# Reordering of the Q, U and ZC stages: gate-norm statistics, head sums, token mixing and rotary steps moved between products on PE, ACT and DVE

A Trainium2 kernel in raw Bass, reviewed for correctness before it was run.

## The reference

~~~python
import jax, jax.numpy as jnp
from jax import lax
import numpy as np
D_MODEL = 1024
BATCH = 1
SEQ = 1024
DEPTH = 2
CHUNK = 64
BRANCH_WIDTH = D_MODEL // 2
N_BRANCHES = 4
HEAD_DIM = 64
N_Q_HEADS = BRANCH_WIDTH // HEAD_DIM
N_KV_HEADS = 2
Q_PER_KV = N_Q_HEADS // N_KV_HEADS
KV_WIDTH = N_KV_HEADS * HEAD_DIM
WINDOW = 128
WINDOW_CHUNKS = WINDOW // CHUNK
ROPE_THETA = 10000.0
POOL_WINDOWS = (2, 4, 8, 16)
N_POOL_GROUPS = len(POOL_WINDOWS)
POOL_GROUP = BRANCH_WIDTH // N_POOL_GROUPS
SGU_CHUNK = 128
N_SGU_GROUPS = 4
SGU_GROUP = BRANCH_WIDTH // N_SGU_GROUPS
CONV_WIDTH = 31
EPS = 1e-6
_SIZES = (
    BRANCH_WIDTH, KV_WIDTH, KV_WIDTH, BRANCH_WIDTH,
    BRANCH_WIDTH, BRANCH_WIDTH,
    BRANCH_WIDTH, BRANCH_WIDTH, BRANCH_WIDTH,
    BRANCH_WIDTH, BRANCH_WIDTH, BRANCH_WIDTH,
    N_BRANCHES * D_MODEL,
)
IN_WIDTH = int(sum(_SIZES))
SPLIT_POINTS = tuple(int(v) for v in np.cumsum(_SIZES)[:-1])
kernel_name = "hybrid_parallel_gated_streaming_block"
def rms_norm(x, g):
    xf = x.astype(jnp.float32)
    y = xf * lax.rsqrt(jnp.mean(xf * xf, axis=-1, keepdims=True) + EPS)
    return (y * g.astype(jnp.float32)).astype(x.dtype)
def layer_norm(x, g, b):
    xf = x.astype(jnp.float32)
    mu = jnp.mean(xf, axis=-1, keepdims=True)
    xc = xf - mu
    y = xc * lax.rsqrt(jnp.mean(xc * xc, axis=-1, keepdims=True) + EPS)
    return (y * g.astype(jnp.float32) + b.astype(jnp.float32)).astype(x.dtype)
def rope_tables(seq):
    pos = jnp.arange(seq, dtype=jnp.float32)
    inv = 1.0 / (ROPE_THETA ** (jnp.arange(0, HEAD_DIM, 2, dtype=jnp.float32) / HEAD_DIM))
    ang = pos[:, None] * inv[None, :]
    return jnp.cos(ang), jnp.sin(ang)
def apply_rope(x, cos, sin):
    xf = x.astype(jnp.float32)
    x1, x2 = jnp.split(xf, 2, axis=-1)
    c = cos[None, :, None, :]
    s = sin[None, :, None, :]
    return jnp.concatenate([x1 * c - x2 * s, x2 * c + x1 * s], axis=-1).astype(x.dtype)
def window_attention(q, k, v, sinks):
    B, S = q.shape[0], q.shape[1]
    nc = S // CHUNK
    qb = q.reshape(B, nc, CHUNK, N_KV_HEADS, Q_PER_KV, HEAD_DIM)
    pad = ((0, 0), ((WINDOW_CHUNKS - 1) * CHUNK, 0), (0, 0), (0, 0))
    kp = jnp.pad(k, pad).reshape(B, nc + WINDOW_CHUNKS - 1, CHUNK, N_KV_HEADS, HEAD_DIM)
    vp = jnp.pad(v, pad).reshape(B, nc + WINDOW_CHUNKS - 1, CHUNK, N_KV_HEADS, HEAD_DIM)
    kb = jnp.concatenate([kp[:, i:i + nc] for i in range(WINDOW_CHUNKS)], axis=2)
    vb = jnp.concatenate([vp[:, i:i + nc] for i in range(WINDOW_CHUNKS)], axis=2)
    scale = HEAD_DIM ** -0.5
    s = jnp.einsum('bcqhgd,bckhd->bchgqk', qb, kb,
                   preferred_element_type=jnp.float32) * scale
    key_chunk = (jnp.arange(nc)[:, None] - (WINDOW_CHUNKS - 1)
                 + (jnp.arange(WINDOW) // CHUNK)[None, :])
    valid = key_chunk >= 0
    s = jnp.where(valid[None, :, None, None, None, :], s, -jnp.inf)
    sink = sinks.astype(jnp.float32).reshape(N_KV_HEADS, Q_PER_KV)[None, None, :, :, None, None]
    m = jnp.maximum(jnp.max(s, axis=-1, keepdims=True), sink)
    p = jnp.exp(s - m)
    p = p / (jnp.sum(p, axis=-1, keepdims=True) + jnp.exp(sink - m))
    o = jnp.einsum('bchgqk,bckhd->bcqhgd', p.astype(vb.dtype), vb)
    return o.reshape(B, S, N_Q_HEADS * HEAD_DIM)
def multiscale_pool(p, w_mix, scale):
    B, S, C = p.shape
    pf = p.astype(jnp.float32)
    cs = jnp.cumsum(pf, axis=1)
    t = jnp.arange(1, S + 1, dtype=jnp.float32)
    outs = []
    for gi, w in enumerate(POOL_WINDOWS):
        lo, hi = gi * POOL_GROUP, (gi + 1) * POOL_GROUP
        c = cs[..., lo:hi]
        lag = jnp.pad(c, ((0, 0), (w, 0), (0, 0)))[:, :S]
        mean = (c - lag) / jnp.minimum(t, float(w))[None, :, None]
        outs.append(mean - pf[..., lo:hi])
    pooled = jnp.stack(outs, axis=2).astype(p.dtype)
    mixed = jnp.einsum('bsgc,gcd->bsgd', pooled, w_mix).reshape(B, S, C)
    return mixed * scale
def spatial_gating(u, v, ln_g, ln_b, w_s, b_s):
    B, S, C = u.shape
    v = layer_norm(v, ln_g, ln_b)
    n = S // SGU_CHUNK
    vb = v.reshape(B, n, SGU_CHUNK, N_SGU_GROUPS, SGU_GROUP)
    blk = jnp.arange(SGU_CHUNK) // CHUNK
    mask = blk[None, :] <= blk[:, None]
    w = jnp.where(mask[None], w_s, jnp.zeros_like(w_s))
    mixed = jnp.einsum('gij,bnjgc->bnigc', w, vb) + b_s.T[None, None, :, :, None]
    return u * mixed.reshape(B, S, C)
def conformer_conv(a, b, conv_w, conv_b, ln_g, ln_b):
    h = a * jax.nn.sigmoid(b)
    C = h.shape[-1]
    h = lax.conv_general_dilated(h, conv_w[:, None, :].astype(h.dtype), window_strides=(1,),
                                 padding=[(CONV_WIDTH - 1, 0)],
                                 dimension_numbers=('NWC', 'WIO', 'NWC'),
                                 feature_group_count=C) + conv_b
    h = layer_norm(h, ln_g, ln_b)
    return jax.nn.silu(h)
def hybrid_layer(x, cos, sin, norm_g, w_in, q_norm_g, k_norm_g, attn_sinks, pool_mix, pool_scale,
                 sgu_ln_g, sgu_ln_b, sgu_w, sgu_b, conv_w, conv_b, conv_ln_g, conv_ln_b,
                 w_branch, w_out):
    B, S, D = x.shape
    h = rms_norm(x, norm_g)
    proj = h @ w_in
    (q, k, v, z_a, p_in, z_b, u, v_sgu, z_c, glu_a, glu_b, z_d,
     merge) = jnp.split(proj, SPLIT_POINTS, axis=-1)
    q = apply_rope(rms_norm(q.reshape(B, S, N_Q_HEADS, HEAD_DIM), q_norm_g), cos, sin)
    k = apply_rope(rms_norm(k.reshape(B, S, N_KV_HEADS, HEAD_DIM), k_norm_g), cos, sin)
    v = v.reshape(B, S, N_KV_HEADS, HEAD_DIM)
    o_a = window_attention(q, k, v, attn_sinks)
    o_b = multiscale_pool(p_in, pool_mix, pool_scale)
    o_c = spatial_gating(u, v_sgu, sgu_ln_g, sgu_ln_b, sgu_w, sgu_b)
    o_d = conformer_conv(glu_a, glu_b, conv_w, conv_b, conv_ln_g, conv_ln_b)
    branches = jnp.stack([o_a * jax.nn.silu(z_a), o_b * jax.nn.silu(z_b),
                          o_c * jax.nn.silu(z_c), o_d * jax.nn.silu(z_d)], axis=2)
    branch_out = jnp.einsum('bsnw,nwd->bsnd', branches, w_branch)
    gates = jax.nn.sigmoid(merge.reshape(B, S, N_BRANCHES, D))
    mixed = jnp.sum(gates * branch_out, axis=2)
    return x + mixed @ w_out
def setup_inputs(seed: int = 0) -> dict:
    key = jax.random.key(seed)
    ks = jax.random.split(key, 20)
    f32 = jnp.float32
    nrm = lambda k, shape, s: jax.random.normal(k, shape, f32) * s
    L, W = DEPTH, BRANCH_WIDTH
    return {
        "x": nrm(ks[0], (BATCH, SEQ, D_MODEL), 1.0),
        "norm_g": 1.0 + nrm(ks[1], (L, D_MODEL), 0.05),
        "w_in": nrm(ks[2], (L, D_MODEL, IN_WIDTH), D_MODEL ** -0.5),
        "q_norm_g": 1.0 + nrm(ks[3], (L, HEAD_DIM), 0.05),
        "k_norm_g": 1.0 + nrm(ks[4], (L, HEAD_DIM), 0.05),
        "attn_sinks": nrm(ks[5], (L, N_Q_HEADS), 0.5),
        "pool_mix": nrm(ks[6], (L, N_POOL_GROUPS, POOL_GROUP, POOL_GROUP), POOL_GROUP ** -0.5),
        "pool_scale": 1.0 + nrm(ks[7], (L, W), 0.1),
        "sgu_ln_g": 1.0 + nrm(ks[8], (L, W), 0.05),
        "sgu_ln_b": nrm(ks[9], (L, W), 0.02),
        "sgu_w": nrm(ks[10], (L, N_SGU_GROUPS, SGU_CHUNK, SGU_CHUNK), SGU_CHUNK ** -0.5),
        "sgu_b": 1.0 + nrm(ks[11], (L, N_SGU_GROUPS, SGU_CHUNK), 0.1),
        "conv_w": nrm(ks[12], (L, CONV_WIDTH, W), CONV_WIDTH ** -0.5),
        "conv_b": nrm(ks[13], (L, W), 0.02),
        "conv_ln_g": 1.0 + nrm(ks[14], (L, W), 0.05),
        "conv_ln_b": nrm(ks[15], (L, W), 0.02),
        "w_branch": nrm(ks[16], (L, N_BRANCHES, W, D_MODEL), W ** -0.5),
        "w_out": nrm(ks[17], (L, D_MODEL, D_MODEL), D_MODEL ** -0.5),
    }
def reference(x, norm_g, w_in, q_norm_g, k_norm_g, attn_sinks, pool_mix, pool_scale,
              sgu_ln_g, sgu_ln_b, sgu_w, sgu_b, conv_w, conv_b, conv_ln_g, conv_ln_b,
              w_branch, w_out):
    cos, sin = rope_tables(x.shape[1])
    h = x
    for l in range(DEPTH):
        h = hybrid_layer(h, cos, sin, norm_g[l], w_in[l], q_norm_g[l], k_norm_g[l], attn_sinks[l],
                         pool_mix[l], pool_scale[l], sgu_ln_g[l], sgu_ln_b[l], sgu_w[l], sgu_b[l],
                         conv_w[l], conv_b[l], conv_ln_g[l], conv_ln_b[l], w_branch[l], w_out[l])
    return h
_drawn_inputs = setup_inputs
def setup_inputs(seed=0):
    import zlib
    import numpy as np
    out = dict(_drawn_inputs(seed))
    spreads = {}
    factors = {'q_norm_g': 8.0,
     'k_norm_g': 8.0,
     'attn_sinks': 8.0,
     'sgu_ln_g': 3.358,
     'sgu_ln_b': 7.84,
     'conv_b': 5.627,
     'conv_ln_g': 3.896,
     'conv_ln_b': 8.0}
    for name, (base, spread) in spreads.items():
        noise = np.random.default_rng([zlib.crc32(name.encode()), seed]).standard_normal(out[name].shape)
        drawn = base * np.exp(spread * noise) if base else spread * noise
        out[name] = __import__('jax').numpy.asarray(drawn.astype(out[name].dtype))
    for name, factor in factors.items():
        out[name] = (out[name] * factor).astype(out[name].dtype)
    return out
~~~

## The kernel before

This version passed the check below.

Parts that the change does not touch are left out, as marked.

~~~python
from contextlib import ExitStack
import concourse.bass as bass
from concourse import mybir
from concourse.alu_op_type import AluOpType as ALU
F32 = mybir.dt.float32
F32R = mybir.dt.float32r
ACT = mybir.ActivationFunctionType
AX = mybir.AxisListType
P = 128
LAYERS = 2
D = 1024
SEQ = 1024
W = 512
HD = 64
CHUNK = 64
NCHUNK = SEQ // CHUNK
KT = D // P
WT = W // P
TT = SEQ // P
HALF = 512
TAPS = 31
PADC = TAPS + 1
SW = PADC + SEQ
POOL_W = (2, 4, 8, 16)
POOL_PAD = 16
PW = POOL_PAD + SEQ
EPS = 1e-6
SCALE = HD ** -0.5
NEG = -1e30
UK = 4
UW = UK * P
RAWS = 6
SLOTS = 4
WARMUP = 18
C_G = 0
C_CW = C_G + KT
C_CB = C_CW + WT * TAPS
C_CLG = C_CB + WT
C_CLB = C_CLG + WT
C_PS = C_CLB + WT
C_SG = C_PS + WT
C_SB = C_SG + WT
C_SINK = C_SB + WT
C_QL = C_SINK + 8
C_QH = C_QL + 1
C_KA = C_QH + 1
C_KB = C_KA + 1
C_N = C_KB + 1
R_BS, R_N = 0, W
MAXS, NMAX, SDIFF, PSUM_, ESINK, DEN, RDEN = range(7)
PLAIN = (("VS", 8), ("KV", 4))
STAGES = (("Q", 2), ("U", 2), ("ZC", 2), ("MC", 4), ("GLU", 4), ("ZA", 2), ("MA", 4), ("P", 2), ("ZB", 2), ("MB", 4),
          ("ZD", 2), ("MD", 4), ("O", 4))
MERGES = ("MC", "MA", "MB", "MD")
GATES = ("ZC", "ZA", "ZB", "ZD")
PROD = ("p1", "p6", "p5", "p7", "p2", "p3", "p4")
BLOCKS = ("B11", "B12", "B22", "B21")
BANK_OF = {"p1": "a", "p6": "b", "p5": "c", "p7": "d", "p2": "a", "p3": "c", "p4": "d",
           "B11": "b", "B12": "a", "B22": "c", "B21": "d"}
TAKEN_BEFORE = {"p1": 0, "p6": 0, "p5": 0, "p7": 0, "p2": 1, "p3": 1, "p4": 1,
                "B11": 1, "B12": 2, "B22": 2, "B21": 2}
TAKES = {"U": (2, 2, 2, 2), "GLU": (2, 1, 3, 3), "P": (2, 1, 2, 2), "Q": (2, 1, 2, 2), "O": (2, 2, 2, 2)}
TAKES.update({st: (3, 2, 3, 3) for st in MERGES}, **{st: (2, 2, 3, 3) for st in GATES})
SQUASHED = {"U": 0, "Q": 0, "P": 0, "GLU": 1, "O": 0}
SQUASHED.update({st: 3 for st in MERGES}, **{st: 4 for st in GATES})
FIRST_OUT = ("w11", "w21", "w12", "w22")
FIRST_BANK = {(0, 0): "b", (0, 1): "a", (1, 0): "d", (1, 1): "c"}
# ... lines 68 to 114 left out
UNIT, FORM, STEP, LAST, FREED, BANK, BANK_N, SQ, SQ_N, SUM, SUM_N = schedule()
UNITS, FORMS, STEPS = len(UNIT), len(FORM), len(STEP)
CONV_GLU, CONV_ZA, CONV_MA, CONV_P, CONV_ZB = 10, 6, 16, 6, 2
def hybrid_block(nc, x, wstream, cols, rows, sgu_wt, pool_mix, rope, ident_in, edge_in, x_rows, out):
    ctx = ExitStack()
    with ctx:
# ... lines 121 to 130 left out
        def sem(name):
            return ctx.enter_context(nc.semaphore(name))
# ... lines 133 to 136 left out
        X_SLOT = {(0, 0): S_F6, (0, 1): S_F5, (1, 0): S_F7, (1, 1): S_B21}
        OPERAND = {"p1": S_B11, "p6": S_F6, "p5": S_F5, "p2": S_B21, "p7": S_F7, "p3": S_B22, "p4": S_F4}
# ... lines 139 to 147 left out
        XQ = {(0, 0): x11, (0, 1): x12, (1, 0): x21, (1, 1): x22}
# ... lines 149 to 223 left out
        acc = ctx.enter_context(nc.psum_tensor("acc", [P, 2, SEQ], F32))
        aux = ctx.enter_context(nc.psum_tensor("aux", [P, 2, SEQ], F32))
        BANK_AP = dict(a=acc[:, 0, 0:HALF], b=acc[:, 0, HALF:SEQ], c=acc[:, 1, 0:HALF], d=acc[:, 1, HALF:SEQ])
        qd = nc.dram_tensor("qd", (P, WT, SEQ), F32).ap()
        rd = nc.dram_tensor("rd", (LAYERS, TT, P), F32).ap()
        od = nc.dram_tensor("od", (TT, P, W), F32).ap()
        md = nc.dram_tensor("md", (KT, 2, P, HALF), F32).ap()
# ... lines 231 to 326 left out
        ROWS_AT = ((), (0, 1, 2), (3, 4, 5), (6, 7), (), (), (), ())
        def x_turn(L, k, t):
            return 2 * KT * L + 2 * k + 1 - t
        X_DONE = [(0, 0), (0, 1), (1, 0), (1, 1)]
        for i in range(1, 4):
            X_DONE += [(2 * i + 1, 1), (2 * i, 0), (2 * i, 1), (2 * i + 1, 0)]
        X_BANK = {**FIRST_BANK, (3, 1): "b"}
# ... lines 334 to 344 left out
        FORM_SRC = {"B11": (x11, S_B11), "B22": (x22, S_B22), "B21": (x21, S_B21), "F5": (x11, S_F5),
                    "F7": (x12, S_F7), "F6": (x22, S_F6), "F4": (x21, S_F4)}
        HIGHS = (("B11", 0), ("B11", 1), ("B22", 0), ("B22", 1), ("F6", 0), ("F6", 1), ("F5", 0), ("F5", 1),
                 ("F7", 0), ("B21", 0), ("F7", 1), ("B21", 1), ("F4", 0), ("F4", 1))
        RESTS = HIGHS
        MADE = [(q, n) for q in ("F5", "F6", "F4") for n in range(2)]
        NEEDS = {"p1": "B11", "p6": "F6", "p5": "F5", "p7": "F7", "p2": "B21", "p3": "B22", "p4": "F4"}
        QK_A = [kraw, qlo[0], qlo[1]]
        QK_B = [kt, qhi[0], qhi[1]]
        QK_AT = (None, ("Q", 0), ("Q", 1))
# ... lines 355 to 379 left out
        FOLDED = ("w11", "w21", "w22", "w12")
# ... lines 381 to 388 left out
        PLACE = {"B11": (0, 0), "B12": (0, 1), "B22": (1, 1), "B21": (1, 0)}
# ... lines 390 to 395 left out
        MIX_SLOT = {"B11": S_B11, "B12": S_B12, "B21": S_B21, "B22": S_B22,
                    "F5": S_F5, "F7": S_F7, "F6": S_F6, "F4": S_F4}
        MIX_HI = [("B11", d) for d in range(4)] + [("F5", d) for d in range(4)]
# ... lines 399 to 401 left out
        MIX_REST = [("B11", d) for d in range(4)] + [("F5", 0), ("F5", 1), ("B21", 0), ("B21", 1)]
# ... lines 403 to 405 left out
        MIX_FORMS = [(q, d) for q in ("F5", "F7", "F6", "F4") for d in range(4)]
        MIX_COUNT = len(MIX_HI)
# ... lines 408 to 562 left out
        def _(pool):
# ... lines 564 to 598 left out
            for L in range(LAYERS):
# ... lines 600 to 605 left out
                for st, n in STAGES:
                    for i in range(n):
# ... lines 608 to 612 left out
                        first, second = wsum[:, 0, :], wsum[:, 1, :]
                        pool.wait_ge(lo_made, split(L, st, i, "p1") - 1)
                        add(first, w21, w22, sums_made)
                        w11 = loaded(L, st, i, "w11")
# ... lines 617 to 628 left out
                        w12 = loaded(L, st, i, "w12")
                        pool.wait_ge(lo_made, split(L, st, i, "p5"))
                        add(first, second, w12, sums_made)
                        if before:
# ... lines 633 to 641 left out
        def _(pe):
            def three(dst, hi, lo, slot, kt0, first, last, cols=slice(0, HALF), resumed=False, half=None):
# ... lines 644 to 651 left out
                return mm
            def pair(L, st, i, between=None):
                between = between or {}
                for q in PROD + (blocks(st, i) if st in MERGES else ()):
# ... lines 656 to 661 left out
                    if (st, i) == ("Q", 0):
                        pe.wait_ge(form_ready, form_n(L, RESTS, NEEDS[q], 0))
                        def half(q=q):
                            pe.wait_ge(form_ready, form_n(L, RESTS, NEEDS[q], 1))
                        pe.wait_ge(vs_taken, 8 * L + (6 if bank in "ab" else 8))
                    if (st, i) == ("O", 1) and q in ("p6", "p5", "p7", "p4"):
                        pe.wait_ge(mix_ready, mix_n(L, {"p6": "F6", "p5": "F5", "p7": "F7", "p4": "F4"}[q], 3))
                    pe.wait_ge(lo_made, split(L, st, i, name))
                    pe.wait_ge(taken[bank], bank_n(L, bank, (st, i), TAKEN_BEFORE[q]))
# ... lines 671 to 706 left out
            def keys_values(L):
                for k in range(4):
                    pe.wait_ge(lo_made, split(L, "KV", k))
                    slot = (L * FORMS + FORM["KV", k]) % SLOTS
                    for tile in range(TT):
                        if k == 0 and tile % 4 == 0:
                            pe.wait_ge(vs_taken, 8 * L + 2 + tile // 2)
                        for e in range(2):
                            kx = 2 * k + e
# ... lines 716 to 736 left out
            def turn_k(L):
# ... lines 738 to 741 left out
                mm.then_inc(turned, 1)
            def sgu_mix(L, groups):
                if groups[0] == 0:
                    pe.wait_ge(vs_ready, 2 * TT * L + TT)
# ... lines 746 to 750 left out
                for g in groups:
# ... lines 752 to 754 left out
                    mm.then_inc(sgu_mixed, 1)
            def head_sums(L, n):
                pe.wait_ge(qk_low, 3 * L + n + 1)
                if n:
# ... lines 759 to 829 left out
            def first_out(L):
                for q in FIRST_OUT:
                    half, tile = {"w11": (0, 0), "w21": (0, 1), "w12": (1, 0), "w22": (1, 1)}[q]
                    pe.wait_ge(lo_made, split(L, "O", 0, q))
                    slot = (L * FORMS + FORM["O", 0, q]) % SLOTS
                    for t in range(2):
                        operand = ("B11", "B12") if half == 0 else ("B21", "B22")
                        if tile == 0:
                            pe.wait_ge(mix_ready, mix_n(L, operand[t], 3))
                        bank = FIRST_BANK[tile, t]
                        if half == 0:
                            pe.wait_ge(taken[bank], bank_n(L, bank, ("O", 0)))
                        s = MIX_SLOT[operand[t]]
                        three(BANK_AP[bank], fhi[s], flo[s], slot, 0, half == 0, half == 1).then_inc(step_done, 1)
            pe.wait_ge(consts_made, 1)
            for _ in range(WARMUP):
                nc.tensor.matmul(acc[:, 1, 0:P], ones, ones, start=True, stop=True)
            for L in range(LAYERS):
                token_major(L)
                keys_values(L)
                pair(L, "Q", 0, {"p3": lambda L=L: turn_k(L), "p4": lambda L=L: row_sums(L)})
                pair(L, "Q", 1, {"p1": lambda L=L: head_sums(L, 0), "p2": lambda L=L: sgu_mix(L, (0, 1)),
                                 "p4": lambda L=L: head_sums(L, 1)})
                pair(L, "U", 0)
                pair(L, "U", 1, {"p2": lambda L=L: sgu_mix(L, (2, 3)), "p4": lambda L=L: head_sums(L, 2)})
                for i in range(2):
                    pair(L, "ZC", i)
                for i in range(4):
                    def before_first(L=L, i=i):
                        if i:
                            weigh_values(L, 2 * i - 1)
                        scores(L, 2 * i)
                    def before_last(L=L, i=i):
                        weigh_values(L, 2 * i)
                        scores(L, 2 * i + 1)
                    pair(L, "MC", i, {"p1": before_first,
                                      "p2": lambda L=L, i=i: turn_probs(L, 2 * i),
                                      "p4": before_last,
                                      "B22": lambda L=L, i=i: turn_probs(L, 2 * i + 1)})
                for i in range(4):
                    pair(L, "GLU", i, {"p1": lambda L=L: weigh_values(L, 7)} if i == 0 else None)
                for i in range(2):
                    pair(L, "ZA", i)
                for i in range(3):
                    pair(L, "MA", i)
                pair(L, "MA", 3, {"p4": lambda L=L: fold(L, 0, ("w11", "w21")),
                                  "B11": lambda L=L: fold(L, 0, ("w22", "w12"))})
                pair(L, "P", 0, {"p7": lambda L=L: fold(L, 1, ("w11", "w21")),
                                 "p2": lambda L=L: fold(L, 1, ("w22", "w12"))})
                pair(L, "P", 1)
                for i in range(2):
                    pair(L, "ZB", i)
                for i in range(4):
                    between = {1: {"B12": lambda L=L: conv_mean(L)}, 2: {"B22": lambda L=L: conv_var(L)}}
# ... lines 884 to 892 left out
        def _(act):
            def copy(dst, src):
                return nc.scalar.activation(dst, src, ACT.Copy)
            def high(f):
# ... lines 897 to 904 left out
                if name in ("p6", "p5", "p7", "p3"):
                    act.wait_ge(sums_made, sum_n(L, key[0], key[1], {"p5": 1, "p6": 2, "p7": 3, "p3": 4}[name]))
                    if name == "p7":
                        src = raw[:, (L * UNITS + UNIT[key[0], key[1], "w21"]) % RAWS, :]
# ... lines 909 to 921 left out
            FORM_KEY = {n: key for key, n in FORM.items()}
# ... lines 923 to 953 left out
            def take_vs(L, tile):
                src = (acc, aux)[tile // 4][:, tile % 4 // 2, :].rearrange("p (t g c) -> p t g c", t=2, g=WT)
                for e in range(2):
                    copy(vs[e][:, :, tile:tile + 2, :].rearrange("p g t c -> p t g c"), src[:, :, 2 * e:2 * e + 2, :]
                         ).then_inc(vs_taken, 1)
            def form_rounded(L, *parts):
                for q, n in parts:
                    src, slot = FORM_SRC[q]
# ... lines 962 to 975 left out
            def begin_pair(L, st, i, after=None):
                act.wait_ge(step_done, stepped(L, st, i, "p1"))
                copy(xs_of(st, i), BANK_AP["a"]).then_inc(taken["a"], 1)
                for q in ("p1", "p6", "p5"):
# ... lines 980 to 1006 left out
            def take_folded(L, i, names):
                for q in names:
# ... lines 1009 to 1012 left out
                    copy(raw[:, u % RAWS, :], aux[:, 0, at:at + HALF]).then_inc(folded, 1)
            def gate_pair(L, st, i, src, after=None):
                begin_pair(L, st, i, after)
                squash(L, st, i, "C22", ACT.Silu)
# ... lines 1017 to 1031 left out
            def merge_pair(L, st, i, after=None):
# ... lines 1033 to 1057 left out
                next_high(L, st, i, "bB")
            def branch_c(j):
                return oc[:, j, :]
            def branch_d(j):
                return conv[:, j, PADC:SW]
            def normal_vs(L, e, tiles):
                act.wait_ge(vs_scales, L + 1)
                for t in tiles:
                    nc.scalar.activation(vs[e][:, :, t, :], vs[e][:, :, t, :], ACT.Identity, bias=shift[:, t:t + 1],
                                         scale=rstd[:, 1, t:t + 1]).then_inc(vs_ready, 1)
            def load_rope(L):
                act.wait_ge(sgu_mixed, 4 * L + 2)
                act.dma_start(cost[:], rope[0]).then_inc(rope_loaded, 16)
                act.dma_start(sint[:], rope[1]).then_inc(rope_loaded, 16)
            def swap_k(L):
                act.wait_ge(qk_summed, 3 * L + 1)
                for r in range(4):
                    act.dma_start(kt[r * 32:(r + 1) * 32, :], kraw[(r ^ 1) * 32:((r ^ 1) + 1) * 32, :]
                                  ).then_inc(swapped, 16)
            def take_kv(L, c):
                act.wait_ge(rms_turned, 16 * (L + 1))
                act.wait_ge(step_done, stepped(L, "KV", 3))
                for t in range(TT):
                    nc.scalar.activation((krow, vt)[c][:, t, :], kv_bank(t)[:, c * P:(c + 1) * P], ACT.Copy,
                                         scale=rms[:, t:t + 1]).then_inc(kv_taken, 1)
            def take_turned_k(L):
                act.wait_ge(turned, L + 1)
                copy(kraw[:], aux[:, 0, :]).then_inc(k_copied, 1)
            def square_a(L, n):
                if n:
                    st, i = QK_AT[n]
# ... lines 1089 to 1094 left out
                else:
                    act.wait_ge(form_ready, form_n(L, RESTS, "F4", 1))
                nc.scalar.activation(tmp[n][:], QK_A[n][:], ACT.Square).then_inc(qk_squared, 1)
            def square_b(L, n):
                st, i = QK_AT[n]
                act.wait_ge(taken["d"], bank_n(L, "d", (st, i), 2))
# ... lines 1101 to 1103 left out
                nc.scalar.activation(sqs[:], QK_B[n][:], ACT.Square).then_inc(qk_squared, 1)
            def square_high(L, n):
                if n:
                    act.wait_ge(qk_added, 2 * L + n)
                else:
                    act.wait_ge(qk_squared, 5 * L + 1)
                copy(sqh[n][:], tmp[n][:]).then_inc(qk_high, 1)
            def inverse_root(L, n):
                act.wait_ge(qk_summed, 3 * L + n + 1)
                nc.scalar.activation(aux[:, n % 2, :], aux[:, n % 2, :], ACT.Ln, bias=epst[:], scale=1.0 / HD
# ... lines 1114 to 1138 left out
            SLOT_LEFT = {"B11": "p1", "F5": "p5", "B12": "p4", "B21": "p2", "B22": "p3", "F7": "p7", "F6": "p6"}
# ... lines 1140 to 1174 left out
            for L in range(LAYERS):
# ... lines 1176 to 1199 left out
                next_high(L, "VS", 7)
                form_rounded(L, ("B22", 0), ("B22", 1))
                next_high(L, "KV", 0)
                form_rounded(L, ("F6", 0), ("F6", 1), ("F5", 0), ("F5", 1))
                next_high(L, "KV", 1)
                form_rounded(L, ("F7", 0), ("B21", 0))
                next_high(L, "KV", 2)
                form_rounded(L, ("F7", 1), ("B21", 1))
                next_high(L, "KV", 3)
                take_kv(L, 0)
                def plain_pair(st, i, first=None, after=None):
                    begin_pair(L, st, i, after)
                    for q in ("p7", "p2", "p3", "p4"):
                        if q == "p2" and first:
                            act.wait_ge(step_done, stepped(L, st, i, "p2"))
                            first()
                        next_high(L, st, i, q)
                        if after and q in after:
                            after[q]()
                def first_of(dst):
                    return lambda: copy(dst[:, 0:HALF], BANK_AP["a"]).then_inc(taken["a"], 1)
                def sgu_scales():
                    act.wait_ge(sgu_var, L + 1)
                    nc.scalar.activation(rstd[:, 0, :], mv[:, :, 1], ACT.Sqrt, bias=epst[:]).then_inc(sgu_root, 1)
                plain_pair("Q", 0, first_of(qlo[0]), {
                    "p1": lambda: take_kv(L, 1), "p6": lambda: form_rounded(L, ("F4", 0), ("F4", 1)),
                    "p2": lambda: (take_turned_k(L), square_a(L, 0), square_high(L, 0)),
                    "p3": sgu_scales, "p4": lambda: normal_vs(L, 0, range(TT))})
                plain_pair("Q", 1, first_of(qlo[1]), {
                    "p1": lambda: (square_a(L, 1), square_b(L, 1), inverse_root(L, 0)),
                    "p6": lambda: swap_k(L), "p5": lambda: square_high(L, 1),
                    "p7": lambda: load_rope(L), "p2": lambda: normal_vs(L, 1, range(TT)),
                    "p3": lambda: inverse_root(L, 1)})
                plain_pair("U", 0, None, {"p6": lambda: square_a(L, 2), "p5": lambda: square_b(L, 2)})
                plain_pair("U", 1, None, {"p1": lambda: square_high(L, 2),                                           "p3": lambda: inverse_root(L, 2)})
                gate_pair(L, "ZC", 0, branch_c)
                gate_pair(L, "ZC", 1, branch_c, {"p6": lambda L=L: stage_keys(L, 0)})
                for i in range(4):
                    merge_pair(L, "MC", i, {"p1": lambda L=L, i=i: exps(L, 2 * i),
                                            "c21": lambda L=L, i=i: exps(L, 2 * i + 1)})
                for i in range(4):
                    begin_pair(L, "GLU", i)
                    next_high(L, "GLU", i, "p7")
                    squash_first(L, "GLU", i, ACT.Sigmoid)
                    next_high(L, "GLU", i, "p2")
                    squash(L, "GLU", i, "C12", ACT.Sigmoid)
                    next_high(L, "GLU", i, "p3")
                    next_high(L, "GLU", i, "p4")
                for i in range(2):
                    gate_pair(L, "ZA", i, branch_c)
                for i in range(3):
                    merge_pair(L, "MA", i)
                merge_pair(L, "MA", 3, {"p3": lambda L=L: take_folded(L, 0, ("w11", "w21")),
                                        "C21": lambda L=L: take_folded(L, 0, ("w22", "w12"))})
                for i in range(2):
                    def first(i=i):
                        copy(pt[tile_of("P", i, 0)][:, POOL_PAD:POOL_PAD + HALF], BANK_AP["a"]).then_inc(taken["a"], 1)
                    plain_pair("P", i, first, None if i else {
                        "p5": lambda L=L: take_folded(L, 1, ("w11", "w21")),
                        "p7": lambda L=L: take_folded(L, 1, ("w22", "w12"))})
                for i in range(2):
                    gate_pair(L, "ZB", i, branch_c)
                def squares(js):
                    for j in js:
# ... lines 1264 to 1351 left out
        def _(dve):
# ... lines 1353 to 1399 left out
            def add_squares(L, n):
                dve.wait_ge(qk_squared, 5 * L + 2 * n + 1)
                add(tmp[n][:], tmp[n][:], sqs[:]).then_inc(qk_added, 1)
            def square_low(L, n):
                dve.wait_ge(qk_high, 3 * L + n + 1)
                sub(tmp_r[n][:], tmp[n][:], sqh[n][:].bitcast(F32)).then_inc(qk_low, 1)
# ... lines 1406 to 1416 left out
            def rotate_q(L, i):
                a_, b_, root, sine = qlo[i], qhi[i], aux[:, 1 - i, :], aux[:, i, 0:HALF]
                a_sine, b_sine = aux[:, i, HALF:SEQ], tmp[1 + i][:, 0:HALF]
                def table(t):
                    at = slice(t * HALF, (t + 1) * HALF)
                    if t == 0:
# ... lines 1423 to 1425 left out
                    mul(root[:, at], cost[:, at], root[:, at])
                def turn(t):
                    at = slice(t * HALF, (t + 1) * HALF)
                    dve.drain()
# ... lines 1430 to 1433 left out
                    scaled(b_[:, at], b_[:, at], allp[:, L, C_QH:C_QH + 1], root[:, at], ALU.mult)
                def join(t):
                    at = slice(t * HALF, (t + 1) * HALF)
                    dve.drain()
# ... lines 1438 to 1442 left out
            def mix_taken(L, g):
                dve.wait_ge(sgu_mixed, 4 * L + g + 1)
                bias = rowb[:, R_BS + g * P:R_BS + (g + 1) * P].unsqueeze(1).to_broadcast([P, TT, P])
                scaled(oc[:, g, :].rearrange("p (n i) -> p n i", i=P),
                       aux[:, g % 2, :].rearrange("p (n i) -> p n i", i=P),
                       allp[:, L, C_SG + g:C_SG + g + 1], bias, ALU.add).then_inc(sgu_taken, 1)
            def sum_x(L, st, i):
                x_ = xs_of(st, i)
                dve.wait_ge(taken["a"], bank_n(L, "a", (st, i), 1))
                dve.wait_ge(step_done, stepped(L, st, i, "p6"))
                add(x_, x_, BANK_AP["b"]).then_inc(taken["b"], 1)
            def sum_v(L, st, i):
                dve.wait_ge(step_done, stepped(L, st, i, "p5"))
                dve.drain()
                add(v1[:], xs_of(st, i), BANK_AP["c"]).then_inc(taken["c"], 1)
            def sum_22(L, st, i, dst):
                dve.wait_ge(step_done, stepped(L, st, i, "p7"))
                dve.drain()
                scaled(dst, v1[:], -1.0, BANK_AP["d"], ALU.subtract).then_inc(taken["d"], 1)
            def sum_12(L, st, i, dst):
                dve.wait_ge(step_done, stepped(L, st, i, "p3"))
                dve.drain()
                return add(dst, v1[:], BANK_AP["c"])
            def sum_21(L, st, i, dst):
                dve.wait_ge(step_done, stepped(L, st, i, "p4"))
                dve.drain()
                return scaled(dst, xs_of(st, i), -1.0, BANK_AP["d"], ALU.subtract)
# ... lines 1470 to 1493 left out
            def gate_rest(L, st, i, q, src):
# ... lines 1495 to 1502 left out
                else:
                    bank = {"C22": "b", "C12": "c", "C21": "d"}[q]
                    sub(blo[:, j, at], BANK_AP[bank], bhi[:, j, at].bitcast(F32)).then_inc(taken[bank], 1)
            def gate_pair(L, st, i, src, tap0=0, tap_n=0, between=None):
                n = [tap0 + tap_n * e // 6 for e in range(7)]
                more = between or {}
# ... lines 1509 to 1526 left out
                taps(L, n[4], n[5])
                sum_12(L, st, i, BANK_AP["c"]).then_inc(taken["c"], 1)
                gate_rest(L, st, i, "C11", src)
                if "12" in more:
                    more["12"]()
                gate(L, st, i, "C12", src)
                sum_21(L, st, i, BANK_AP["d"]).then_inc(taken["d"], 1)
                gate_rest(L, st, i, "C12", src)
                if "21" in more:
# ... lines 1536 to 1567 left out
            def merge_sums(L, st, i, between):
# ... lines 1569 to 1573 left out
                between[2]()
                sum_12(L, st, i, v1[:]).then_inc(taken["c"], 1)
                between[3]()
                sum_21(L, st, i, xs_of(st, i)).then_inc(taken["d"], 1)
                for n, q in enumerate(blocks(st, i)):
                    between[4 + n]()
# ... lines 1580 to 1612 left out
            def pool_steps(L, j):
# ... lines 1614 to 1626 left out
                return [lambda e=e: doubled(e) for e in range(len(levels) - 1)] + [finished]
            def branch_c(j):
                return oc[:, j, :]
            def branch_d(j):
# ... lines 1631 to 1644 left out
            for L in range(LAYERS):
                if L:
                    norms(L)
                nc.vector.tensor_scalar(nsink[:], allp[:, L, C_SINK:C_SINK + 8], -1.0, None, ALU.mult)
                def row_bias():
                    dve.wait_ge(row_summed, L + 1)
                    for g in range(WT):
# ... lines 1652 to 1656 left out
                    nc.vector.memset(heads[r * HD:(r + 1) * HD, r * HD:(r + 1) * HD], 1.0)
                    nc.vector.memset(heads[r * HD:(r + 1) * HD, (1 - r) * HD:(2 - r) * HD], 0.0)
                nc.vector.memset(bones, 0.0)
                dve.drain()
                for r in range(4):
                    nc.vector.memset(bones[r * 32:(r + 1) * 32, r * 32:(r + 1) * 32], 1.0)
                dve.wait_ge(rows_loaded, 32 * (L + 1))
                nc.vector.memset(sgt[CHUNK:P, :, 0:CHUNK], 0.0).then_inc(bias_made, 1)
                dve.wait_ge(spread_loaded, 16 * (L + 1))
                for k, t in [(k, t) for half, t in ((0, 0), (0, 1), (1, 1), (1, 0)) for k in range(UK * half, UK * half + UK)]:
                    h_scale(L, k, t)
                    if (k, t) == (KT - 1, 1):
                        form_rest(L, ("B11", 0), ("B11", 1))
                        form(L, "F5")
                form_rest(L, ("B22", 0), ("B22", 1))
                form(L, "F6")
                def gate_stats(tiles):
                    for t in tiles:
                        for e in range(2):
                            nc.vector.bn_stats(stv[:, t, e, :], vs[e][:, :, t, :])
                form_rest(L, ("F6", 0), ("F6", 1), ("F5", 0), ("F5", 1))
                dve.wait_ge(vs_taken, 8 * L + 8)
                gate_stats(range(TT))
                form_rest(L, ("F7", 0), ("B21", 0), ("F7", 1), ("B21", 1))
                form(L, "F4")
                sum_x(L, "Q", 0)
                sum_v(L, "Q", 0)
                sum_22(L, "Q", 0, qhi[0][:, HALF:SEQ])
                form_rest(L, ("F4", 0), ("F4", 1))
                for t in range(TT):
                    nc.vector.bn_aggr(mv[:, t, :], stv[:, t, :, :])
                dve.wait_ge(rms_turned, 16 * (L + 1))
                for _ in range(2):
                    dve.drain()
                    op = mul(mv[:, :, 1], mv[:, :, 1], rms[:])
                op.then_inc(sgu_var, 1)
                sum_12(L, "Q", 0, qlo[0][:, HALF:SEQ]).then_inc(taken["c"], 1)
                square_low(L, 0)
                dve.wait_ge(sgu_root, L + 1)
                nc.vector.reciprocal(rstd[:, 1, :], rstd[:, 0, :])
                dve.drain()
                mul(rstd[:, 1, :], rstd[:, 1, :], rms[:])
                dve.drain()
                scaled(shift[:], mv[:, :, 0], -1.0, rstd[:, 1, :], ALU.mult).then_inc(vs_scales, 1)
                sum_21(L, "Q", 0, qhi[0][:, 0:HALF]).then_inc(taken["d"], 1)
                row_bias()
                add_squares(L, 1)
                sum_x(L, "Q", 1)
                sum_v(L, "Q", 1)
                square_low(L, 1)
                sum_22(L, "Q", 1, qhi[1][:, HALF:SEQ])
                mix_taken(L, 0)
                mix_taken(L, 1)
                sum_12(L, "Q", 1, qlo[1][:, HALF:SEQ]).then_inc(taken["c"], 1)
                sum_21(L, "Q", 1, qhi[1][:, 0:HALF]).then_inc(taken["d"], 1)
                table, turn, join = rotate_q(L, 0)
                for i in range(2):
                    a_, b_ = oc[:, 2 * i, :], oc[:, 2 * i + 1, :]
                    if i:
                        turn(1)
                        join(1)
                    else:
                        rotate_k(L)
                    sum_x(L, "U", i)
                    if i:
                        add_squares(L, 2)
                    else:
                        normal_k(L)
                    sum_v(L, "U", i)
                    if i == 0:
                        table(0)
                        turn(0)
                    sum_22(L, "U", i, BANK_AP["b"])
                    if i:
                        square_low(L, 2)
                        mix_taken(L, 2)
                        mix_taken(L, 3)
                    dve.drain()
                    mul(b_[:, HALF:SEQ], b_[:, HALF:SEQ], BANK_AP["b"]).then_inc(taken["b"], 1)
                    dve.wait_ge(step_done, stepped(L, "U", i, "p2"))
                    mul(a_[:, 0:HALF], a_[:, 0:HALF], BANK_AP["a"]).then_inc(taken["a"], 1)
                    if i == 0:
                        join(0)
                    sum_12(L, "U", i, BANK_AP["c"])
                    dve.drain()
                    mul(a_[:, HALF:SEQ], a_[:, HALF:SEQ], BANK_AP["c"]).then_inc(taken["c"], 1)
                    if i == 0:
                        table(1)
                    sum_21(L, "U", i, BANK_AP["d"])
                    dve.drain()
                    mul(b_[:, 0:HALF], b_[:, 0:HALF], BANK_AP["d"]).then_inc(taken["d"], 1)
                dve.drain()
                table, turn, join = rotate_q(L, 1)
                table(0)
                turn(0)
                gate_pair(L, "ZC", 0, branch_c, 0, 0, {"x": lambda: join(0), "11": lambda: (table(1), turn(1))})
                join(1)
                gate_pair(L, "ZC", 1, branch_c)
                for i in range(4):
                    m = 2 * i
                    if i:
                        take_o(L, m - 1)
                    row_max(L, m)
                    sum_x(L, "MC", i)
                    prob_norm(L, m)
                    sum_v(L, "MC", i)
                    sum_22(L, "MC", i, y1[:])
                    take_probs(L, m)
                    sum_12(L, "MC", i, v1[:]).then_inc(taken["c"], 1)
                    row_max(L, m + 1)
                    take_o(L, m)
                    sum_21(L, "MC", i, xs_of("MC", i)).then_inc(taken["d"], 1)
                    merge_block(L, "MC", i, "B11")
                    prob_norm(L, m + 1)
                    merge_block(L, "MC", i, "B12")
                    take_probs(L, m + 1)
                    merge_block(L, "MC", i, "B22")
                    merge_block(L, "MC", i, "B21")
                take_o(L, 7)
                nc.vector.memset(conv[:, 0:WT, 0:PADC], 0.0)
                for i in range(4):
                    hid = conv[:, i + 1, PADC:SW]
                    n = [max(0, i - 1) * CONV_GLU + (CONV_GLU * e // 5 if i else 0) for e in range(6)]
                    taps(L, n[0], n[1])
                    sum_x(L, "GLU", i)
                    taps(L, n[1], n[2])
                    sum_v(L, "GLU", i)
                    taps(L, n[2], n[3])
                    sum_22(L, "GLU", i, y1[:])
                    taps(L, n[3], n[4])
                    sum_12(L, "GLU", i, BANK_AP["c"]).then_inc(taken["c"], 1)
                    if i == 2:
                        for p in range(2):
# ... lines 1790 to 1793 left out
                    mul(hid[:, HALF:SEQ], y1[:], BANK_AP["c"]).then_inc(taken["c"], 1)
                    sum_21(L, "GLU", i, BANK_AP["d"]).then_inc(taken["d"], 1)
                    dve.wait_ge(taken["a"], bank_n(L, "a", ("GLU", i), 2))
                    dve.drain()
# ... lines 1798 to 1817 left out
                taps(L, at + 2, at + CONV_P - 1)
                sum_12(L, "P", 0, pt[2][:, POOL_PAD + HALF:PW]).then_inc(taken["c"], 1)
                taps(L, at + CONV_P - 1, at + CONV_P)
                at += CONV_P
                sum_21(L, "P", 0, pt[3][:, POOL_PAD:POOL_PAD + HALF]).then_inc(taken["d"], 1)
                for n in range(4):
                    dve.wait_ge(m_added[n], 16 * adds_before(L, "MB"))
# ... lines 1825 to 1837 left out
                widest[1]()
                sum_12(L, "P", 1, pt[0][:, POOL_PAD + HALF:PW]).then_inc(taken["c"], 1)
                widest[2]()
                sum_21(L, "P", 1, pt[1][:, POOL_PAD:POOL_PAD + HALF]).then_inc(taken["d"], 1)
                widest[3]()
                widest[4]()
# ... lines 1844 to 1948 left out
                for i in range(1, 4):
# ... lines 1950 to 1975 left out
                    next_rest(i, 3)
                    dve.wait_ge(step_done, stepped(L, "O", i, "p4"))
                    dve.drain()
                    sub(x_block(2 * i + 1, 0), x_block(2 * i + 1, 0), BANK_AP["d"]).then_inc(taken["d"], 1)
# ... lines 1980 to 1990 left out
def kernel(**inputs):
# ... lines 1992 to 2008 left out
    for l in range(LAYERS):
        w_in, w_br, w_out = a["w_in"][l], a["w_branch"][l], a["w_out"][l]
        def pair(cols_a, cols_b, wb=None, d=None, layout=units):
            ta, tb = layout(w_in[:, cols_a]), layout(w_in[:, cols_b])
            stream.append(np.stack([ta[0], tb[0], tb[1], ta[1]]))
# ... lines 2014 to 2050 left out
    for l in range(LAYERS):
# ... lines 2052 to 2056 left out
        cols.append(np.concatenate([tiles(a["norm_g"][l]), cwt, tiles(a["conv_b"][l]),
# ... lines 2058 to 2060 left out
                                    np.tile(a["q_norm_g"][l][:32], 4)[:, None],
                                    np.tile(a["q_norm_g"][l][32:], 4)[:, None],
                                    np.tile(a["k_norm_g"][l], 2)[:, None],
                                    np.tile(np.roll(a["k_norm_g"][l], 32), 2)[:, None]], axis=1))
# ... lines 2065 to 2072 left out
    rope = np.ascontiguousarray(np.stack([
        np.tile(t.astype(np.float32).T, (4, 1)) for t in (np.cos(ang), np.sin(ang))]))
# ... lines 2075 to 2081 left out
    args = [nc.dram_tensor(k, v.shape, mybir.dt.from_np(v.dtype), kind="ExternalInput").ap()
            for k, v in arrays.items()]
    res = nc.dram_tensor("out", (D, SEQ), F32, kind="ExternalOutput").ap()
# ... lines 2085 to 2088 left out
~~~

## The change

The change spreads side work more evenly across the Q, U and first ZC pairs, so that the tensor engine is not held up by DVE or ACT. The layer-norm statistics of the gate are cut into three pieces and slotted around the sums of Q pair 0, so those sums leave their banks sooner. The variance root and the first half of the normalisation, `normal_vs(L, 0, ...)`, move from Q pair 0 to Q pair 1. Head sums 0 and 1, token mixing 0 and 1, inverse roots 0 and 1, the key swap and the rope load each move one or two products later to match, and `join(1)`, the end of the last query rotation, moves inside the first ZC pair.

~~~diff
--- before.py
+++ after.py
@@ -847,11 +847,10 @@
             for L in range(LAYERS):
                 token_major(L)
                 keys_values(L)
                 pair(L, "Q", 0, {"p3": lambda L=L: turn_k(L), "p4": lambda L=L: row_sums(L)})
-                pair(L, "Q", 1, {"p1": lambda L=L: head_sums(L, 0), "p2": lambda L=L: sgu_mix(L, (0, 1)),
-                                 "p4": lambda L=L: head_sums(L, 1)})
-                pair(L, "U", 0)
+                pair(L, "Q", 1, {"p5": lambda L=L: head_sums(L, 0), "p3": lambda L=L: sgu_mix(L, (0, 1))})
+                pair(L, "U", 0, {"p1": lambda L=L: head_sums(L, 1)})
                 pair(L, "U", 1, {"p2": lambda L=L: sgu_mix(L, (2, 3)), "p4": lambda L=L: head_sums(L, 2)})
                 for i in range(2):
                     pair(L, "ZC", i)
                 for i in range(4):
@@ -1221,17 +1220,18 @@
                 def sgu_scales():
                     act.wait_ge(sgu_var, L + 1)
                     nc.scalar.activation(rstd[:, 0, :], mv[:, :, 1], ACT.Sqrt, bias=epst[:]).then_inc(sgu_root, 1)
                 plain_pair("Q", 0, first_of(qlo[0]), {
-                    "p1": lambda: take_kv(L, 1), "p6": lambda: form_rounded(L, ("F4", 0), ("F4", 1)),
-                    "p2": lambda: (take_turned_k(L), square_a(L, 0), square_high(L, 0)),
-                    "p3": sgu_scales, "p4": lambda: normal_vs(L, 0, range(TT))})
+                    "p1": lambda: take_kv(L, 1), "p5": lambda: form_rounded(L, ("F4", 0), ("F4", 1)),
+                    "p2": lambda: (take_turned_k(L), square_a(L, 0), square_high(L, 0))})
                 plain_pair("Q", 1, first_of(qlo[1]), {
-                    "p1": lambda: (square_a(L, 1), square_b(L, 1), inverse_root(L, 0)),
-                    "p6": lambda: swap_k(L), "p5": lambda: square_high(L, 1),
-                    "p7": lambda: load_rope(L), "p2": lambda: normal_vs(L, 1, range(TT)),
-                    "p3": lambda: inverse_root(L, 1)})
-                plain_pair("U", 0, None, {"p6": lambda: square_a(L, 2), "p5": lambda: square_b(L, 2)})
+                    "p1": lambda: (square_a(L, 1), square_b(L, 1)),
+                    "p6": lambda: (sgu_scales(), normal_vs(L, 0, range(TT))),
+                    "p5": lambda: inverse_root(L, 0),
+                    "p7": lambda: (square_high(L, 1), swap_k(L)),
+                    "p3": lambda: load_rope(L), "p4": lambda: normal_vs(L, 1, range(TT))})
+                plain_pair("U", 0, None, {"p1": lambda: inverse_root(L, 1), "p6": lambda: square_a(L, 2),
+                                          "p5": lambda: square_b(L, 2)})
                 plain_pair("U", 1, None, {"p1": lambda: square_high(L, 2),                                           "p3": lambda: inverse_root(L, 2)})
                 gate_pair(L, "ZC", 0, branch_c)
                 gate_pair(L, "ZC", 1, branch_c, {"p6": lambda L=L: stage_keys(L, 0)})
                 for i in range(4):
@@ -1674,38 +1674,40 @@
                     for t in tiles:
                         for e in range(2):
                             nc.vector.bn_stats(stv[:, t, e, :], vs[e][:, :, t, :])
                 form_rest(L, ("F6", 0), ("F6", 1), ("F5", 0), ("F5", 1))
-                dve.wait_ge(vs_taken, 8 * L + 8)
-                gate_stats(range(TT))
                 form_rest(L, ("F7", 0), ("B21", 0), ("F7", 1), ("B21", 1))
                 form(L, "F4")
+                dve.wait_ge(vs_taken, 8 * L + 8)
+                gate_stats(range(2))
                 sum_x(L, "Q", 0)
                 sum_v(L, "Q", 0)
                 sum_22(L, "Q", 0, qhi[0][:, HALF:SEQ])
                 form_rest(L, ("F4", 0), ("F4", 1))
+                gate_stats(range(2, 5))
+                sum_12(L, "Q", 0, qlo[0][:, HALF:SEQ]).then_inc(taken["c"], 1)
+                sum_21(L, "Q", 0, qhi[0][:, 0:HALF]).then_inc(taken["d"], 1)
+                square_low(L, 0)
+                gate_stats(range(5, TT))
                 for t in range(TT):
                     nc.vector.bn_aggr(mv[:, t, :], stv[:, t, :, :])
                 dve.wait_ge(rms_turned, 16 * (L + 1))
                 for _ in range(2):
                     dve.drain()
                     op = mul(mv[:, :, 1], mv[:, :, 1], rms[:])
                 op.then_inc(sgu_var, 1)
-                sum_12(L, "Q", 0, qlo[0][:, HALF:SEQ]).then_inc(taken["c"], 1)
-                square_low(L, 0)
+                row_bias()
+                sum_x(L, "Q", 1)
                 dve.wait_ge(sgu_root, L + 1)
                 nc.vector.reciprocal(rstd[:, 1, :], rstd[:, 0, :])
                 dve.drain()
                 mul(rstd[:, 1, :], rstd[:, 1, :], rms[:])
                 dve.drain()
                 scaled(shift[:], mv[:, :, 0], -1.0, rstd[:, 1, :], ALU.mult).then_inc(vs_scales, 1)
-                sum_21(L, "Q", 0, qhi[0][:, 0:HALF]).then_inc(taken["d"], 1)
-                row_bias()
                 add_squares(L, 1)
-                sum_x(L, "Q", 1)
                 sum_v(L, "Q", 1)
+                sum_22(L, "Q", 1, qhi[1][:, HALF:SEQ])
                 square_low(L, 1)
-                sum_22(L, "Q", 1, qhi[1][:, HALF:SEQ])
                 mix_taken(L, 0)
                 mix_taken(L, 1)
                 sum_12(L, "Q", 1, qlo[1][:, HALF:SEQ]).then_inc(taken["c"], 1)
                 sum_21(L, "Q", 1, qhi[1][:, 0:HALF]).then_inc(taken["d"], 1)
@@ -1748,10 +1750,10 @@
                 dve.drain()
                 table, turn, join = rotate_q(L, 1)
                 table(0)
                 turn(0)
-                gate_pair(L, "ZC", 0, branch_c, 0, 0, {"x": lambda: join(0), "11": lambda: (table(1), turn(1))})
-                join(1)
+                gate_pair(L, "ZC", 0, branch_c, 0, 0, {"x": lambda: join(0), "22": lambda: (table(1), turn(1)),
+                                                       "11": lambda: join(1)})
                 gate_pair(L, "ZC", 1, branch_c)
                 for i in range(4):
                     m = 2 * i
                     if i:
~~~

## The check

The check is the build for the chip, then a run in the instruction-level simulator with its race detector on. The run must end, and the outputs must be finite and agree with the reference within bounds. The ways it can end:

A. it passes
B. a data race: two accesses to the same memory (SBUF, PSUM or DRAM) that nothing orders, a PSUM bank conflict among them
C. a semaphore race: a wait that different increments can meet, or an increment or clear that is not ordered with a wait and can change what the wait sees
D. deadlock or hang: instructions wait on each other for ever, whether the build finds the cycle, the simulator stops, or the run times out
E. NaN or inf turns up in an output or on the way
F. wrong values: finite, but they differ from the reference by more than the check allows
G. a read of memory that was never written or still holds another tile's data, or an access out of bounds
H. the build refuses the kernel: no space, an operand or instruction that the hardware rules do not allow, or a check of the builder such as low-precision accumulation
I. the chip stops the program with an error

## The review, before the run

**Cross-engine order, Q pair 0.** DVE's `form_rest(L, ("F4", 0), ("F4", 1))` needs ACT's `form_rounded` of F4, now after `next_high(Q,0,p5)`. DVE reaches it after `sum_22`, which needs p7. The weights of p7 were prepared during KV, so there is no cycle. `square_a(L, 0)` waits for the F4 rest, which needs nothing later from ACT.

**Q pair 1.**
- ACT blocks after p6 on `sgu_var` and `vs_scales`. DVE posts `vs_scales` after `row_bias()` and `sum_x(L, "Q", 1)`. Those need `row_sums` (before Q0 p4), ACT's first copy of bank a, and step p6. All come earlier.
- `head_sums(L, 0)` before p5 needs `qk_low` 3L+1. DVE posts that before `sgu_var`.
- `sgu_mix(0,1)` before p3 needs `vs_ready` at 16L+8, posted by `normal_vs(0)` after p6.
- `load_rope` waits for `sgu_mixed` 4L+2 after p3, which PE has already passed.
- `square_high(L, 1)` needs `qk_added` 2L+1. DVE adds right after `vs_scales`, and ACT has posted the squares. No deadlock found.

**Counts.** `qk_squared` stays at five per layer in the order 0, 1a, 1b, 2a, 2b. `qk_high`, `qk_low` and `qk_summed` stay at 3 per layer, and `vs_ready` at 16 with e=0 first. `taken["c"]` and `taken["d"]` keep their order within each pair.

**PSUM `aux`.** PE still runs turn_k, row_sums, head_sums 0, mix 0 and 1, head_sums 1, mix 2 and 3, head_sums 2. The old placement already needed explicit waits for each reuse, and those helper bodies are unchanged. `inverse_root(L, 1)` at U0 p1 precedes DVE's `table(0)`, which needs it. No new bank sharing found.

**ZC.** `join(0)` still precedes `table(1)`, `turn(1)` and `join(1)`. `turn` and `join` each drain. The `"22"` hook of `gate_pair` lies in omitted lines. The size of that gap fits its presence, but it is unproved.

**DVE against itself.** This deserves the least trust. The code treats DVE's own results as unordered until a `dve.drain()` or a semaphore. `sum_v`, `sum_22`, `sum_12` and `sum_21` each drain first. `reciprocal`, `mul` and `scaled` on `rstd` have drains between them. Two overlapping memsets of `bones` do too. ACT likewise waits on its own `qk_squared` before `square_high(L, 0)`. The Trainium skill's VectorE page says the pipeline flush between operations is no visibility fence, and that a same-engine read after write wants a semaphore.

Previously all sixteen `bn_stats` were followed by `sum_v` and `sum_22`, with their drains, before `bn_aggr`. Now:
- Tiles 0–1 are drained by `sum_v` and `sum_22`. Safe.
- Tiles 2–4 are drained by `sum_12` and `sum_21`. Safe.
- Tiles 5–7 come from `gate_stats(range(5, TT))`. The next instructions are `nc.vector.bn_aggr(mv[:, t, :], stv[:, t, :, :])` for t = 0..7.

Between the writes of `stv[:, 5..7]` and their reads there is no drain, wait or semaphore. `square_low` runs before these writes. `dve.wait_ge(rms_turned, ...)` and the next `dve.drain()` come after the `bn_aggr` loop. Seven DVE instructions lie between the last write of tile 7 and its read. The skill's measurement found one intervening operation enough on silicon, but a detector that follows order rather than time would not accept distance. The values would probably be right in an in-order run, so a race report is likelier than wrong numbers.

**Other DVE chains.** `mv` to `mul`, `rstd` to `shift`, `xs` to `v1`, and `row_bias` to `mix_taken` all keep a drain. `vs` is normalised in place only after `vs_scales`, which follows all the statistics. Shapes, dtypes and numerics are unchanged.

Chances: A 14%, B 74%, C 2%, D 4%, E 1%, F 3%, G 1%, H 1%, I 0%.

Forecast: B

## The result

The version failed with a data race.

~~~text
RaceCondition: Single-core race (core 0)
READ(stv_137) without proper synchronization with prior op WRITE(stv_137) which is DVE instruction #86, but this READ is only synchronized with DVE instructions through #83.
Prior Instruction I-18106 : DVE BNStats out=[dt.float32@stv_137_set+60:[[96, 128], [1, 6]]] in=[dt.float32@vsa_96_set+640:[[2048, 128], [1024, 2], [1, 128]]] 
Current Instruction I-18117 : DVE BNStatsAggregate out=[dt.float32@mv_138_set+10:[[16, 128], [1, 2]]] in=[dt.float32@stv_137_set+60:[[96, 128], [1, 12]]] 
~~~

## The repair

A later version passed the same check. Against the failing version:

~~~diff
--- before.py
+++ after.py
@@ -1682,18 +1682,19 @@
                 sum_x(L, "Q", 0)
                 sum_v(L, "Q", 0)
                 sum_22(L, "Q", 0, qhi[0][:, HALF:SEQ])
                 form_rest(L, ("F4", 0), ("F4", 1))
                 gate_stats(range(2, 5))
                 sum_12(L, "Q", 0, qlo[0][:, HALF:SEQ]).then_inc(taken["c"], 1)
                 sum_21(L, "Q", 0, qhi[0][:, 0:HALF]).then_inc(taken["d"], 1)
                 square_low(L, 0)
                 gate_stats(range(5, TT))
+                dve.drain()
                 for t in range(TT):
                     nc.vector.bn_aggr(mv[:, t, :], stv[:, t, :, :])
                 dve.wait_ge(rms_turned, 16 * (L + 1))
                 for _ in range(2):
                     dve.drain()
                     op = mul(mv[:, :, 1], mv[:, :, 1], rms[:])
                 op.then_inc(sgu_var, 1)
                 row_bias()
                 sum_x(L, "Q", 1)
~~~

## Why

The code that fails is this run of DVE work after the change:

`square_low(L, 0)`
`gate_stats(range(5, TT))`
`for t in range(TT):`
`nc.vector.bn_aggr(mv[:, t, :], stv[:, t, :, :])`

`gate_stats` writes `stv` with `bn_stats`, and the loop reads it back with `bn_aggr`. Both run on DVE. No drain, wait or semaphore stands between the last three tiles' writes and their reads.

The offsets in the message identify the accesses. A row of `stv` has 96 elements: 8 tiles, 2 halves, 6 statistics each. Offset 60 is 5 × 12, so the write covers 6 elements at tile 5, e = 0. Its input offset of 640 is 5 × 128, again tile 5, in the tensor the tool names `vsa`. The read starts at the same 60 and takes 12 elements, both halves of tile 5. Its output at `mv` offset 10 is 5 × 2, tile 5 once more.

The instruction names fit the same count. `gate_stats(range(5, TT))` issues six `bn_stats`. If these are I-18106 to I-18111, then `bn_aggr` for t = 0 to 5 are I-18112 to I-18117. The reported pair is I-18106 and I-18117, eleven apart, which leaves no room for another numbered instruction.

The first tile refused is also the expected one. Tiles 0 and 1 are written before `sum_v` and `sum_22`, and tiles 2 to 4 before `sum_12` and `sum_21`. Each of those sums runs `dve.drain()` before its own arithmetic, so the reads for t = 0 to 4 pass.

The last drain before the loop is the one inside `sum_21`. After it come that function's `scaled`, the `sub` of `square_low`, and then the tile 5 write. This agrees with a read ordered only through #83 while the write is #86. Which instruction carries #83 is not settled, because it is not shown whether drains are numbered.

The wait and the drain that come next are too late. `dve.wait_ge(rms_turned, 16 * (L + 1))` and the `dve.drain()` in the two-trip loop follow the `bn_aggr` loop.

Before the change, all sixteen `bn_stats` were followed by `sum_x`, `sum_v` and `sum_22` ahead of `bn_aggr`. The drains in `sum_v` and `sum_22` ordered the statistics as a side effect. The change put the last three tiles directly in front of their readers and lost that cover.

The repair adds one line, `dve.drain()`, between `gate_stats(range(5, TT))` and the loop. Every `stv` write then finishes before any `bn_aggr` starts. This is a real ordering, since a drain waits for the engine to go idle; it does not merely quiet the checker. The other lines of that hunk are context.

All other moves stayed as they were and the repaired version passed. The head sums, token mixing, key swap, rope load and the `"22"` hook in the first ZC pair are therefore not part of the fault.

The message names only tile 5, e = 0. Tile 5, e = 1, and tiles 6 and 7 have the same gap in the code, but no run reported them.

## On a chip

Harm on a chip looks unlikely, though nothing shown ran there. The Trainium skill's VectorE page says the pipeline flush does not make a same-engine read after write safe, but also that one intervening DVE instruction removed the stale reads it measured. Counting from the code, at least seven `bn_aggr` or `bn_stats` instructions separate each tile's last write from its read; those measurements did not cover `bn_stats`, so the program has no stated guarantee.

## The review in hindsight

The review named the cause and the right letter. What decided it was splitting the sixteen `bn_stats` by the drains that follow each piece, instead of treating `gate_stats` as one block. It concluded that "Between the writes of `stv[:, 5..7]` and their reads there is no drain, wait or semaphore", and the tool's first report is the first tile of that group.

Its comparison with the old order showed how the drains in `sum_v` and `sum_22` had covered the statistics. It also noticed that the nearest later drain comes only after the `bn_aggr` loop.

Its remark that a detector "would not accept distance" held: the reported read comes eleven instructions after the write, with ten between them by the code's count, and was still refused. The `"22"` hook it left as "unproved" was kept unchanged in the version that passed.

## What to carry to other kernels

When work is cut into pieces and moved on one engine, check for each piece which drain or semaphore now lies between its writes and its readers on that same engine. A drain inside an unrelated helper may have been the only ordering, and moving the work past it removes the ordering without changing any wait count. Intervening instructions do not count as order for the race detector. The piece placed last, next to its reader, is the one to examine first.
